# A change to a kernel

A Trainium2 kernel in raw Bass. Each change is traced through the code before it is run; then its result is given, and at the end why.

## The inputs

From the reference program:

~~~python
D_MODEL = 1024
BATCH = 1
SEQ = 256
DEPTH = 2
CHUNK = 64
Q_BLOCK = 128
D_FF = 2816
EPS = 1e-6
MLA_HEADS = 8
MLA_NOPE = 64
MLA_ROPE = 32
MLA_QK = MLA_NOPE + MLA_ROPE
MLA_V = 64
Q_LORA = 256
KV_LORA = 128
ROPE_BASE = 10000.0
RWKV_HEADS = 8
RWKV_HEAD = 64
RWKV_W = RWKV_HEADS * RWKV_HEAD
DECAY_LORA = 64
A_LORA = 64
GATE_LORA = 160
GN_EPS = 64e-5
MLA_W = MLA_HEADS * MLA_V
MIX_W = MLA_W + RWKV_W
MLA_IN = Q_LORA + KV_LORA + MLA_ROPE
RWKV_SIZES = (RWKV_W, DECAY_LORA, RWKV_W, RWKV_W, A_LORA, GATE_LORA)
RWKV_IN = sum(RWKV_SIZES)
N_IN = MLA_IN + RWKV_IN
kernel_name = 'hybrid_mla_rwkv7_macaron_encoder'
f32 = jnp.float32
_drawn_inputs = setup_inputs
def setup_inputs(seed: int = 0) -> dict:
    key = jax.random.key(seed)
    ks = jax.random.split(key, 40)
    cnt = [0]
    L = DEPTH
    def nxt():
        kk = ks[cnt[0]]
        cnt[0] += 1
        return kk
    def nrm(shape, scale):
        return jax.random.normal(nxt(), shape, jnp.float32) * scale
    def gain(shape):
        return 1.0 + nrm(shape, 0.05)
    def unif(shape, lo, hi):
        return jax.random.uniform(nxt(), shape, jnp.float32, lo, hi)
    return {
        'x': nrm((BATCH, SEQ, D_MODEL), 1.0),
        'ffn1_norm': gain((L, D_MODEL)),
        'ffn1_w_gate': nrm((L, D_MODEL, D_FF), D_MODEL ** -0.5),
        'ffn1_w_up': nrm((L, D_MODEL, D_FF), D_MODEL ** -0.5),
        'ffn1_w_down': nrm((L, D_FF, D_MODEL), D_FF ** -0.5),
        'mix_norm': gain((L, D_MODEL)),
        'w_in': nrm((L, D_MODEL, N_IN), D_MODEL ** -0.5),
        'q_lat_norm': gain((L, Q_LORA)),
        'w_q_up': nrm((L, Q_LORA, MLA_HEADS * MLA_QK), Q_LORA ** -0.5),
        'kv_lat_norm': gain((L, KV_LORA)),
        'w_kv_up': nrm((L, KV_LORA, MLA_HEADS * (MLA_NOPE + MLA_V)), KV_LORA ** -0.5),
        'q_norm': gain((L, MLA_QK)),
        'k_norm': gain((L, MLA_QK)),
        'shift_mu': unif((L, RWKV_IN), 0.0, 1.0),
        'w0': unif((L, RWKV_W), -4.0, 0.0),
        'w2': nrm((L, DECAY_LORA, RWKV_W), 0.5 * DECAY_LORA ** -0.5),
        'a0': nrm((L, RWKV_W), 0.1),
        'a2': nrm((L, A_LORA, RWKV_W), A_LORA ** -0.5),
        'g2': nrm((L, GATE_LORA, RWKV_W), GATE_LORA ** -0.5),
        'k_k': 0.85 + nrm((L, RWKV_W), 0.05),
        'k_a': gain((L, RWKV_W)),
        'r_k': nrm((L, RWKV_HEADS, RWKV_HEAD), 0.1),
        'gn_gain': gain((L, RWKV_W)),
        'gn_bias': nrm((L, RWKV_W), 0.02),
        'out_norm_mla': gain((L, MLA_W)),
        'out_norm_rwkv': gain((L, RWKV_W)),
        'w_out': nrm((L, MIX_W, D_MODEL), MIX_W ** -0.5),
        'ffn2_norm': gain((L, D_MODEL)),
        'ffn2_w_gate': nrm((L, D_MODEL, D_FF), D_MODEL ** -0.5),
        'ffn2_w_up': nrm((L, D_MODEL, D_FF), D_MODEL ** -0.5),
        'ffn2_w_down': nrm((L, D_FF, D_MODEL), D_FF ** -0.5),
    }
def setup_inputs(seed=0):
    import zlib
    import numpy as np
    out = dict(_drawn_inputs(seed))
    spreads = {}
    factors = {'k_k': 2.86, 'gn_bias': 3.239, 'ffn2_norm': 2.701}
    for name, (base, spread) in spreads.items():
        noise = np.random.default_rng([zlib.crc32(name.encode()), seed]).standard_normal(out[name].shape)
        drawn = base * np.exp(spread * noise) if base else spread * noise
        out[name] = __import__('jax').numpy.asarray(drawn.astype(out[name].dtype))
    for name, factor in factors.items():
        out[name] = (out[name] * factor).astype(out[name].dtype)
    return out
~~~

## The kernel

This version passes the check below. Parts that the changes do not touch are left out, as marked.

~~~python
from contextlib import ExitStack
import numpy as np
import concourse.bass as bass
from concourse import mybir
F32 = mybir.dt.float32
F32R = mybir.dt.float32r
BF16 = mybir.dt.bfloat16
I32 = mybir.dt.int32
ALU = mybir.AluOpType
ACT = mybir.ActivationFunctionType
AX_X = mybir.AxisListType.X
P = 128
SEQ, D, DEPTH, F = 256, 1024, 2, 2816
DT, FT = D // P, F // P
H, NOPE, ROPE, DV = 8, 64, 32, 64
QK = NOPE + ROPE
QL, KVL = 256, 128
RW, HEAD, C = 512, 64, 64
NC = SEQ // C
HP = RW // P
# ... lines 21 to 29 left out
EPS, GN_EPS = 1e-6, 64e-5
DECAY = float(np.exp(-0.5))
# ... lines 32 to 34 left out
ROWS = [("ffn1_norm", "ffn1_norm", 0, 8), ("mix_norm", "mix_norm", 0, 8), ("ffn2_norm", "ffn2_norm", 0, 8),
# ... lines 36 to 40 left out
        ("gn_gain", "gn_gain", 0, 4), ("gn_bias", "gn_bias", 0, 4),
# ... lines 42 to 46 left out
for _name, _, _, _k in ROWS:
    ROW[_name] = _n
    _n += _k
NROWS = _n
# ... lines 51 to 57 stand in the diff
NCONST = _n
def shape_constants():
    c = np.zeros((P, NCONST), np.float32)
    def put(name, a):
        lo, hi = CONST[name]
        c[:, lo:hi] = np.asarray(a, np.float32).reshape(P, hi - lo)
    i = np.arange(P)
    row, col = (i % C)[:, None], np.arange(C)[None, :]
    same = (i[:, None] // C) == (i[None, :] // C)
    put("ident", np.eye(P))
    put("ones", np.ones((P, P)))
# ... lines 69 to 74 stand in the diff
        s = 1 << k
        lev.append((row // (2 * s) == col // (2 * s)) & (row // s > col // s))
    put("level", np.concatenate(lev, 1))
    put("level1T", (row // 2 == col // 2) & (row < col))
    put("reset", np.broadcast_to((np.arange(SEQ) % C != 0)[None], (P, SEQ)))
    inv = np.float32(10000.0) ** (-np.arange(0, ROPE, 2, dtype=np.float32) / np.float32(ROPE))
    ang = np.arange(SEQ, dtype=np.float32)[:, None] * inv[None, :].astype(np.float32)
    put("cos", np.cos(ang).reshape(2, P, 16).transpose(1, 0, 2))
    put("sin", np.sin(ang).reshape(2, P, 16).transpose(1, 0, 2))
    put("tail", i >= NOPE)
# ... lines 85 to 87 left out
        self.sem, self.names, self.n = sem, names, 0
        assert len(set(names)) == len(names)
    def at(self, rnd, name):
        return rnd * len(self.names) + (self.names.index(name) + 1)
    def step(self, name):
        assert self.names[self.n % len(self.names)] == name, (name, self.names[self.n % len(self.names)])
        self.n += 1
        return 1
RW_TILES = ["gp", "wa"] + [f"{v}{i}" for v in "krv" for i in range(4)] + ["g0"]
MIX_TILES = ["q0", "q1", "kv"] + RW_TILES
MIX_BLOCKS = (["q0", "q1", "kv", "gp", "wa", "k0", "k1", "k2", "k3", "kvup", "r0", "qup0", "qup1", "r1", "r2", "r3"]
# ... lines 99 to 128 left out
def newton(prefix):
    return [f"{prefix}_{s}" for s in ("shift", "seed") + tuple(f"{x}{i}" for i in range(3) for x in ("sq", "err", "y"))]
# ... lines 131 to 136 left out
def max_steps(p):
    return [f"mask{p}", f"max{p}", f"nmax{p}"]
def pair(name):
    return [f"{name}_{b}" for b in range(2)]
MIX_V = (["prm1", "prm", "omm", "half_wa", "one_k", "half_k", "qkcol"] + NORM_V
         + ["pr_q0", "pr_q1", "pr_kv"] + tile_steps("gp") + tile_steps("wa", "lat_ms", *newton("lat")) + tile_steps("k0")
         + tile_steps("k1", "lat_n") + tile_steps("k2", "kg", "kr_m", "kr", "lat_lo") + tile_steps("k3", "kv_e")
         + tile_steps("r0", "kkms", *newton("kk"), "kkw", "lc") + tile_steps("r1", "kk", "kk2", "a_c", "b_c") + tile_steps("r2")
         + tile_steps("r3") + tile_steps("v0", "p1a0", "p1a1", "p1_0", "p1_1") + tile_steps("v1")
         + tile_steps("v2", "kmod") + tile_steps("v3", "r_c") + ["pr_g0", "t0_0", "t0_1", "sh_g0"]
         + pair("um1") + ["kss", "qkms"] + newton("qk") + ["rqs", "k_c", "tc1_0"] + pair("br") + ["tc1_1"]
         + pair("um2") + ["kn", "kx", "tc2_0"] + pair("gk") + ["tc2_1", "qg"]
# ... lines 149 to 156 stand in the diff
                   "mu_k3", "lw", "kksq", "kv_e", "mu_r0", "ksq0", "qe0", "qe1", "E", "einv", "mu_r1", "ksq", "qsq0",
# ... lines 158 to 164 stand in the diff
            + (pair("tb") if k == 1 else [])
# ... lines 166 to 172 stand in the diff
def build(nc, x, par, w, consts, out):
    with ExitStack() as ctx:
        def sb(name, shape, dt=F32):
# ... lines 176 to 178 left out
        bank = [ctx.enter_context(nc.psum_tensor(f"bank{i}", [P, 512], F32)) for i in range(8)]
# ... lines 180 to 195 left out
        root = sb("root", [P, 3, 32])
# ... lines 197 to 213 left out
        def unit(i, n=1):
            return work[:, i:i + n, :].rearrange("p u n -> p (u n)")
        def stacks(i):
            return unit(i).rearrange("p (g i) -> p g i", g=G)
# ... lines 218 to 224 stand in the diff
        AR = double(12)
        bC, kC = stacks(14), stacks(15)
        M1, M2 = (gram[:, i].rearrange("p s g i -> p g s i") for i in range(2))
        b_tok, k_tok, v_tok = (tokens[:, i] for i in range(3))
        tC, pC, uC = stacks(6), stacks(7), stacks(1)
        rec = unit(3).rearrange("p (s h i) -> p s h i", s=4, h=HP)
        yT, yN, ysc = unit(6), unit(5), unit(14)
        lat = unit(14)[:, 0:768].rearrange("p (t n) -> p t n", t=3)
        lat_sq = unit(15)[:, 0:768].rearrange("p (t n) -> p t n", t=3)
# ... lines 234 to 240 left out
        V = vals[:].rearrange("p (t h d) -> p t h d", t=2, h=H)
        prob = soft[:].rearrange("p (h k) -> p h k", h=H)
        probT = [unit(u)[:, 512 * i:512 * (i + 1)] for u in (4, 8, 0) for i in range(2)]
# ... lines 244 to 250 left out
        def con(name):
            lo, hi = CONST[name]
            return cst[:, lo:hi]
        ident = con("ident")
        def col(name, i=0):
            return prm[:, ROW[name] + i:ROW[name] + i + 1]
# ... lines 257 to 271 left out
        mix_dve, mix_act, mix_pe = Steps(sem("mix_dve"), MIX_V), Steps(sem("mix_act"),
                                                                       MIX_A), Steps(sem("mix_pe"), MIX_P)
# ... lines 274 to 388 left out
        def _(act):
# ... lines 390 to 396 left out
            def norm(st, phase, gain, between):
                def squares(i):
                    if phase:
                        act.wait_ge(x_ready, quarter(phase, i))
                    return nc.scalar.activation(xsq[:, i % 2, 512 * (i // 2):512 * (i // 2 + 1)], x_quarter(i), ACT.Square,
                                                scale=D ** -0.5, accum_out=stat[:, 192 + i:193 + i])
# ... lines 403 to 413 left out
            def ffn(l, which):
# ... lines 415 to 428 left out
                def down(f, parity):
                    tile = rnd * FT + f
                    act.wait_ge(h_steps, tile * 4 + 9)
                    nc.scalar.activation(ft[:, parity, :], gs[:, parity, :], ACT.Tanh,
                                         scale=0.5).then_inc(tanh_done, 1)
# ... lines 434 to 439 left out
            def mixing(l):
                def ahead(i):
                    name = MIX_BLOCKS[i]
                    split(mix_block(l, name), block_width(name),
                          (half_in[name], 16 * (l + 1)) if name in half_in else None)
                def mu(t):
                    i = RW_TILES.index(t) % 2
                    act.wait_ge(mix_dve.sem, mix_dve.at(l, f"pr_{t}"))
                    nc.scalar.activation(shift[:, i, 1:SEQ + 1], scaled[:, i, :], ACT.Copy,
                                         scale=col(*mu_col(t))).then_inc(mix_act.sem, mix_act.step(f"mu_{t}"))
# ... lines 450 to 456 left out
                def exps(p):
                    act.wait_ge(mix_dve.sem, mix_dve.at(l, f"nmax{p}"))
                    for t in range(2):
                        for j in range(2):
                            i, h = 4 * p + 2 * t + j, 2 * p + j
                            src = bank[2][:, P * j:P * (j + 1)] if t == 0 else bank[3][:, SEQ * j:SEQ * (j + 1)]
                            dst = prob[:, h, 0:P] if t == 0 else prob[:, h, P:3 * P]
                            ins = nc.scalar.activation(dst, src, ACT.Exp, bias=stat[:, 96 + i:97 + i],
                                                       scale=rqs[:, H * t + h:H * t + h + 1],
# ... lines 466 to 500 left out
                nc.scalar.activation(zl, zl, ACT.Identity, bias=half[:, 16:17],
                                     scale=-DECAY / 2).then_inc(mix_act.sem, mix_act.step("lw"))
                act.wait_ge(mix_dve.sem, mix_dve.at(l, "sh_k3"))
                for j in range(4):
                    ins = nc.scalar.activation(sc[:, SEQ * j:SEQ * (j + 1)], kT[:, SEQ * j:SEQ * (j + 1)], ACT.Square,
                                               scale=col("k_k", j))
# ... lines 507 to 531 left out
                nc.scalar.activation(einv, lc, ACT.Exp, scale=-1.0).then_inc(mix_act.sem, mix_act.step("einv"))
# ... lines 533 to 546 left out
                for b in range(2):
                    act.wait_ge(mix_pe.sem, mix_pe.at(l, f"gb{b}"))
                    nc.scalar.activation(M1[:, 8 * b:8 * b + 8, 0, :], bank[4 + b][:].rearrange("p (g i) -> p g i", g=8),
                                         ACT.Copy).then_inc(mix_act.sem, mix_act.step(f"m1_{b}"))
# ... lines 551 to 557 left out
                nc.scalar.activation(lora[64:96, 2, :], lora[64:96, 2, :], ACT.Tanh,
                                     scale=0.5).then_inc(mix_act.sem, mix_act.step("gs0"))
                def kept_p(k):
                    for b in range(2):
                        act.wait_ge(mix_pe.sem, mix_pe.at(l, f"p{k}_{b}"))
                        dst = solved[:, 8 * b:8 * b + 8, :] if k == LEVELS else pC[:, 8 * b:8 * b + 8, :]
                        nc.scalar.activation(dst, bank[2 + b][:].rearrange("p (g i) -> p g i", g=8),
                                             ACT.Copy).then_inc(mix_act.sem, mix_act.step(f"pc{k}_{b}"))
                def kept_tokens(name, dst):
                    for b in range(2):
                        act.wait_ge(mix_pe.sem, mix_pe.at(l, f"{name}_{b}"))
                        nc.scalar.activation(dst[:, 8 * b:8 * b + 8, :], bank[6 + b][:].rearrange("p (g i) -> p g i", g=8),
                                             ACT.Copy).then_inc(mix_act.sem, mix_act.step(f"{name}_{b}"))
                def kept_qk(m):
                    hq, s = m // 2, m % 2
                    for t in range(2):
                        act.wait_ge(mix_pe.sem, mix_pe.at(l, f"Q{m}_{t}"))
                        nc.scalar.activation(qkT[s][hq][0:QK, :, P * t:P * (t + 1)],
                                             bank[6 + t][0:QK, :].rearrange("p (h n) -> p h n", h=4), ACT.Copy,
                                             scale=qkcol[0:QK, s:s + 1]).then_inc(mix_act.sem, mix_act.step(f"Q{m}_{t}"))
# ... lines 578 to 588 left out
                act.wait_ge(mix_dve.sem, mix_dve.at(l, "rk"))
                kept_qk(2)
                kept_qk(3)
# ... lines 592 to 602 stand in the diff
                exps(1)
# ... lines 604 to 613 stand in the diff
                for i in range(2):
                    act.wait_ge(mix_pe.sem, mix_pe.at(l, f"yT{i}"))
                    for f in (2 * i, 2 * i + 1):
                        nc.scalar.activation(xhi[:, f, :], bank[2 + f][:, 0:SEQ],
                                             ACT.Copy, scale=col("out_norm_mla", f)).then_inc(mix_act.sem, mix_act.step(f"yhi{f}"))
                    for t in range(2):
                        ins = nc.scalar.activation(scrap2[:, 512 * t + SEQ * i:512 * t + SEQ * (i + 1)],
                                                   ymla[:, t, SEQ * i:SEQ * (i + 1)], ACT.Square,
# ... lines 622 to 632 stand in the diff
            act.wait_ge(once, ONCE)
            for l in range(DEPTH):
                ffn(l, 0)
# ... lines 636 to 638 left out
        def _(dve):
# ... lines 640 to 642 left out
            def split(b, width=1024):
                dve.wait_ge(hi_ready, b.number + 1)
                V_.tensor_tensor(wlo[:, b.slot, 0:width], raw[:, b.slot, 0:width],
                                 whi[:, b.slot, 0:width].bitcast(F32), ALU.subtract).then_inc(lo_ready, 1)
            def rsqrt(st, rnd, prefix, n, dst=None):
                v, y, t = (root[:, i, 0:n] for i in range(3))
                def did(name, ins):
                    ins.then_inc(st.sem, st.step(f"{prefix}_{name}"))
                    dve.wait_ge(st.sem, st.at(rnd, f"{prefix}_{name}"))
# ... lines 652 to 660 left out
            def norm(st, sta, stp, rnd, phase, gain, b0, between, before_row, residual=None):
# ... lines 662 to 664 left out
                for i in range(4):
# ... lines 666 to 669 left out
                    ins.then_inc(st.sem, st.step(f"lo{i}"))
                between()
                dve.wait_ge(sta.sem, sta.at(rnd, "sq"))
                V_.scalar_tensor_tensor(root[:, 0, 0:2], stat[:, 192:194], EPS, stat[:, 194:196], ALU.add,
                                        ALU.add).then_inc(st.sem, st.step("ms"))
                dve.wait_ge(st.sem, st.at(rnd, "ms"))
# ... lines 676 to 678 left out
                V_.tensor_copy(R[:], bank[b0][:, 0:SEQ]).then_inc(st.sem, st.step("row"))
                dve.wait_ge(st.sem, st.at(rnd, "row"))
            def parameters(l):
# ... lines 682 to 685 left out
                V_.tensor_scalar(omm[:], prm[:, m:m + MU_N], -1.0, 1.0, ALU.mult, ALU.add).then_inc(mix_dve.sem, mix_dve.step("omm"))
                V_.tensor_scalar(half[:, 0:8], prm[:, ROW["w0"]:ROW["w0"] + 8], 0.5, None,
                                 ALU.mult).then_inc(mix_dve.sem, mix_dve.step("half_wa"))
                V_.tensor_scalar(half[:, 8:12], prm[:, ROW["k_a"]:ROW["k_a"] + 4], -0.5, 1.0, ALU.mult,
                                 ALU.add).then_inc(mix_dve.sem, mix_dve.step("one_k"))
                V_.tensor_scalar(half[:, 12:16], prm[:, ROW["k_a"]:ROW["k_a"] + 4], 0.5, None,
                                 ALU.mult).then_inc(mix_dve.sem, mix_dve.step("half_k"))
                V_.tensor_tensor(qkcol[:], prm[:, ROW["q_norm"]:ROW["q_norm"] + 2], con("tail").to_broadcast((P, 2)),
                                 ALU.add).then_inc(mix_dve.sem, mix_dve.step("qkcol"))
            def ffn_residual(l, which):
                def quarter_of(i):
# ... lines 697 to 700 left out
                    V_.scalar_tensor_tensor(x_quarter(i), bank[i][:], 0.25, x_quarter(i), ALU.mult,
                                            ALU.add).then_inc(x_ready, 1)
# ... lines 703 to 748 left out
            def mixing(l):
                def ahead(i):
                    split(mix_block(l, MIX_BLOCKS[i]), block_width(MIX_BLOCKS[i]))
                def tiles(v, j):
                    return v[:, SEQ * j:SEQ * (j + 1)]
                def chunked(v):
                    return v.rearrange("p (h c i) -> p c h i", h=HP, c=NC)
# ... lines 756 to 770 left out
                def scale(t):
# ... lines 772 to 895 left out
                    V_.tensor_tensor(eight(pC, b), eight(pC, b), con("eyes").unsqueeze(1).to_broadcast((P, 8, C)),
                                     ALU.add).then_inc(mix_dve.sem, mix_dve.step(f"p1_{b}"))
# ... lines 898 to 910 left out
                upper = con("upper").rearrange("p (s i) -> p s i", s=2)
# ... lines 912 to 930 left out
                V_.tensor_tensor(stat[:, 16:32].rearrange("p (t h) -> p t h", t=2),
                                 stat[:, 16:32].rearrange("p (t h) -> p t h", t=2),
                                 stat[:, 32:34].unsqueeze(2).to_broadcast((P, 2, H)),
                                 ALU.add).then_inc(mix_dve.sem, mix_dve.step("kss"))
                dve.wait_ge(mix_dve.sem, mix_dve.at(l, "kss"))
                V_.tensor_scalar(root[:, 0, :], stat[:, 0:32], 1.0 / QK, EPS, ALU.mult,
                                 ALU.add).then_inc(mix_dve.sem, mix_dve.step("qkms"))
                dve.wait_ge(mix_dve.sem, mix_dve.at(l, "qkms"))
                rsqrt(mix_dve, l, "qk", 32)
                V_.tensor_scalar(rqs, root[:, 1, 0:16], SCALE, None, ALU.mult).then_inc(mix_dve.sem, mix_dve.step("rqs"))
                dve.wait_ge(mix_dve.sem, mix_dve.at(l, "kmod"))
                per_chunk(lambda c: V_.tensor_tensor(grouped(kC)[:, c], chunked(kmod)[:, c],
                                                     chunked(einv)[:, c], ALU.mult)).then_inc(mix_dve.sem, mix_dve.step("k_c"))
# ... lines 944 to 969 left out
                for t in range(2):
                    x1, x2 = qk[:, 0, H * t:H * (t + 1), NOPE:NOPE + 16], qk[:, 0, H * t:H * (t + 1), NOPE + 16:QK]
# ... lines 972 to 977 left out
                x1, x2 = (qk[:, 0, :, o:o + 16] for o in (NOPE, NOPE + 16))
                m4 = [v.rearrange("p t h d -> p (t h) d") for v in turning]
                V_.tensor_tensor(x1, m4[0], m4[1], ALU.subtract)
                V_.tensor_tensor(x2, m4[2], m4[3], ALU.add).then_inc(mix_dve.sem, mix_dve.step("qr"))
# ... lines 982 to 988 left out
                V_.tensor_scalar(lora[:, 1, :], lora[:, 1, :], 0.5, 0.5, ALU.mult,
                                 ALU.add).then_inc(mix_dve.sem, mix_dve.step("gs0"))
                V_.tensor_scalar(lora[64:96, 2, :], lora[64:96, 2, :], 0.5, 0.5, ALU.mult,
                                 ALU.add).then_inc(mix_dve.sem, mix_dve.step("gs1"))
                kept_t(4, 0), kept_t(4, 1)
                masked_u(5)
                def four(i):
                    return bank[i][:, 0:256].rearrange("p (h i) -> p h i", h=HP)
                def bonus_half(b):
# ... lines 998 to 1006 stand in the diff
                    if c in (1, 2):
                        bonus_half(c - 1)
# ... lines 1009 to 1012 left out
                    if c < NC - 1:
# ... lines 1014 to 1016 left out
                        if c:
                            V_.tensor_tensor(new, grown, rec[:, 2 + c % 2], ALU.add).then_inc(mix_dve.sem, mix_dve.step(f"sa{c}"))
                            dve.wait_ge(mix_dve.sem, mix_dve.at(l, f"sa{c}"))
                            grown = new
                        V_.tensor_tensor(new, grown, E_c[:, c, :, C:C + 1].to_broadcast((P, HP, HEAD)),
# ... lines 1022 to 1038 stand in the diff
                rinv = stat[:, 144:160].rearrange("p (b t j) -> p b t j", b=4, t=2)
                def normalised(i):
                    dve.wait_ge(mix_pe.sem, mix_pe.at(l, f"pv{i}"))
# ... lines 1042 to 1054 stand in the diff
                V_.tensor_copy(sc.rearrange("p (g i) -> p g i", g=16),
                               root[:, 1, 0:16].unsqueeze(2).to_broadcast((P, 16, 64))).then_inc(mix_dve.sem, mix_dve.step("gvw"))
                out0 = MIX_BLOCKS.index("out0")
                def low_part(f):
                    dve.wait_ge(mix_act.sem, mix_act.at(l, f"yhi{f}"))
                    V_.scalar_tensor_tensor(xlo[:, f, :], bank[2 + f][:, 0:SEQ],
                                            col("out_norm_mla", f), xhi[:, f, :].bitcast(F32), ALU.mult,
                                            ALU.subtract).then_inc(mix_dve.sem, mix_dve.step(f"ylo{f}"))
                low_part(0), low_part(1)
# ... lines 1064 to 1086 stand in the diff
                    V_.scalar_tensor_tensor(xlo[:, 4 + j, :], tiles(yN, j), col("out_norm_rwkv", j),
                                            xhi[:, 4 + j, :].bitcast(F32), ALU.mult,
                                            ALU.subtract).then_inc(mix_dve.sem, mix_dve.step(f"ylo{4 + j}"))
                ahead(out0 + 5)
                dve.wait_ge(mix_act.sem, mix_act.at(l, "ysq"))
                V_.tensor_tensor(root[:, 2, 0:2], stat[:, 160:162], stat[:, 162:164],
                                 ALU.add).then_inc(mix_dve.sem, mix_dve.step("yss"))
                dve.wait_ge(mix_dve.sem, mix_dve.at(l, "yss"))
                V_.tensor_scalar(root[:, 0, 0:2], root[:, 2, 0:2], 1.0 / (H * DV), EPS, ALU.mult,
                                 ALU.add).then_inc(mix_dve.sem, mix_dve.step("yms"))
# ... lines 1097 to 1099 left out
                for i in range(4):
                    V_.scalar_tensor_tensor(x_quarter(i), bank[i][:], ymr[:, i % 2:i % 2 + 1], x_quarter(i), ALU.mult,
                                            ALU.add).then_inc(mix_dve.sem, mix_dve.step(f"resm{i}"))
                ahead(out0 + 6)
                dve.wait_ge(mix_pe.sem, mix_pe.at(l, "rms"))
                V_.tensor_scalar(root[:, 0, 0:2], bank[0][:, 0:2], 1.0 / RW, EPS, ALU.mult,
                                 ALU.add).then_inc(mix_dve.sem, mix_dve.step("rms"))
# ... lines 1107 to 1120 left out
        def _(pe):
            mm = nc.tensor.matmul
# ... lines 1123 to 1126 left out
            def turn(out, in_):
                n = in_.shape[0]
                return nc.tensor.transpose(out, in_, ident[0:n, 0:n])
            def both(out, lhs, rhs, start, stop, **kw):
                for half in (LO, UP):
                    ins = mm(out[half], lhs[half], rhs[half], start=start, stop=stop, **kw)
                return ins
# ... lines 1134 to 1151 left out
            def norm_rows(st, stv, rnd, b0):
# ... lines 1153 to 1155 left out
                ins.then_inc(st.sem, st.step("rb"))
# ... lines 1157 to 1171 left out
            def ffn(l, which):
                rnd = l * 2 + which
                turn_x(l * 3 + 2 * which)
                def gate(f, parity):
# ... lines 1176 to 1181 left out
                    def row():
# ... lines 1183 to 1197 left out
                        pe.wait_ge(ffn_dve.sem, ffn_dve.at(rnd, "row"))
# ... lines 1199 to 1211 left out
            def mixing(l):
# ... lines 1213 to 1240 left out
                pe.wait_ge(mix_dve.sem, mix_dve.at(l, "row"))
# ... lines 1242 to 1306 left out
                for b in range(2):
# ... lines 1308 to 1310 left out
                    ins.then_inc(mix_pe.sem, mix_pe.step(f"gb{b}"))
# ... lines 1312 to 1319 left out
                eyes = con("eyes")
# ... lines 1321 to 1330 left out
                def fill(name):
                    for b in range(2):
                        if name in before:
                            st, what = before[name]
                            pe.wait_ge(st.sem, st.at(l, f"{what}_{b}"))
# ... lines 1336 to 1341 left out
                        if name in ("gk", "gl"):
                            c = b + (2 if name == "gl" else 0)
                            pe.wait_ge(mix_dve.sem, mix_dve.at(l, "k_c"))
                            for h in range(HP):
                                ins = both(out[:, P * h:P * (h + 1)], kC[:, 4 * c + h, :],
                                           AR[:, 4 * c + h].rearrange("p s i -> p (s i)"), True, True)
                        if name in ("tb", "tk", "tv"):
                            if name == "tk":
                                pe.wait_ge(mix_dve.sem, mix_dve.at(l, "k_c"))
                            if name == "tv":
                                pe.wait_ge(mix_dve.sem, mix_dve.at(l, "sh_v3"))
# ... lines 1353 to 1359 stand in the diff
                            for j in range(4):
                                ins = turn(out[0:QK, P * j:P * (j + 1)], qk[:, s, H * b + 4 * hq + j, :])
                        ins.then_inc(mix_pe.sem, mix_pe.step(f"{name}_{b}"))
                for k in LV:
                    for b in range(2):
# ... lines 1365 to 1367 left out
                        for j in range(8):
                            g = 8 * b + j
                            ins = both(bank[4 + b][:, 64 * j:64 * (j + 1)], M1[:, g, 0, :], tC[:, g, :], True, True)
# ... lines 1371 to 1391 left out
                def gate_tile(i):
                    if i:
                        pe.wait_ge(mix_act.sem, mix_act.at(l, f"gT{i - 1}"))
# ... lines 1395 to 1399 left out
                    mm(o, g2b[:, n], lora[0:96, 2, :], start=False, stop=True).then_inc(mix_pe.sem,
# ... lines 1401 to 1406 left out
                for c in range(NC):
# ... lines 1408 to 1431 left out
                    if c < NC - 1:
                        for h in range(HP):
                            g, o = 4 * c + h, bank[6][:, 64 * h:64 * (h + 1)]
                            both(o, k_tok[:, g, :], v_tok[:, g, :], True, False)
                            ins = both(o, b_tok[:, g, :], rec[:, 1, h, :], False, True)
                        ins.then_inc(mix_pe.sem, mix_pe.step(f"s{c}"))
                    if c == 2:
                        pe.wait_ge(mix_dve.sem, mix_dve.at(l, "bonus1"))
                    for h in range(HP):
                        g, o = 4 * c + h, y_b[:, 256 * (c % 2) + 64 * h:256 * (c % 2) + 64 * (h + 1)]
                        both(o, v_tok[:, g, :], M2[:, g, 1, :], True, False)
                        ins = both(o, rec[:, 1, h, :], M1[:, g, 1, :], False, c == 0)
                        if c:
                            ins = both(o, rec[:, 2 + c % 2, h, :], AR[:, g, 1, :], False, True)
# ... lines 1446 to 1462 stand in the diff
                    if j == 0:
                        st = mix_act if b else mix_dve
                        pe.wait_ge(st.sem, st.at(l, f"pT{3 * b + 2}"))
                        if b:
                            pe.wait_ge(st.sem, st.at(l, "pT4"))
# ... lines 1468 to 1476 stand in the diff
                    pe.wait_ge(mix_dve.sem, mix_dve.at(l, f"o{i}"))
                    for f in (2 * i, 2 * i + 1):
                        for t in range(2):
# ... lines 1480 to 1501 stand in the diff
                    attended(h)
                def output(k):
                    b = blk(f"out{k}")
                    pe.wait_ge(mix_dve.sem, mix_dve.at(l, f"ylo{max(k, 1)}"))
                    for q in range(4):
                        n, s = slice(P * (q % 2), P * (q % 2 + 1)), slice(512 * (q // 2), 512 * (q // 2 + 1))
                        ins = three(bank[4 * (k // 4) + q][:], xhi[:, k, n], xlo[:, k, n], whi[:, b.slot, s],
                                    wlo[:, b.slot, s], k % 4 == 0, k % 4 == 3, skip_group_check=True)
# ... lines 1510 to 1515 stand in the diff
                spread_heads(6).then_inc(mix_pe.sem, mix_pe.step("gvb"))
                output(1)
                output(2)
                output(3)
                pe.wait_ge(mix_dve.sem, mix_dve.at(l, "gy"))
# ... lines 1521 to 1531 left out
            def first_gains(l):
                pe.wait_ge(rows1_in, l * 16 + 16)
                turn(bank[4][:, 0:8], rows1[:]).then_inc(mix_pe.sem, mix_pe.step("prm1"))
# ... lines 1535 to 1563 left out
~~~

## The check

Each version is built for the chip and then run in the instruction-level simulator with its race detector on. The run must end, and the outputs must be finite and agree with the reference within bounds. A version can fail by a data race, a semaphore race, a deadlock, NaN or inf, wrong values, a read of memory that it has not written, or a refusal by the build. The simulator fills memory that was never written with NaN and refuses most reads of bytes that still belong to an earlier tile.

## Change 1, to the kernel above

~~~diff
--- before.py
+++ after.py
@@ -51,7 +51,7 @@
 MU_N = ROW["mu_wa"] + 1 - ROW["mu_r"]
 CONST = {}
 _n = 0
-for _name, _k in [("ident", 128), ("ones", 128), ("onesbd", 128), ("meanbd", 128), ("eyes", 64), ("upper", 128),
+for _name, _k in [("ident", 128), ("ones", 128), ("onesbd", 128), ("meanbd", 128), ("eyes", 64), ("centre", 64), ("upper", 128),
                   ("level", LEVELS * 64), ("level1T", 64), ("reset", 256), ("cos", 32), ("sin", 32), ("tail", 1)]:
     CONST[_name] = (_n, _n + _k)
     _n += _k
@@ -69,6 +69,7 @@
     put("onesbd", same)
     put("meanbd", same / HEAD)
     put("eyes", row == col)
+    put("centre", (row == col) - np.float32(1 / HEAD))
     put("upper", np.concatenate([row < col, row <= col], 1))
     lev = []
     for k in range(1, LEVELS + 1):
@@ -149,8 +150,8 @@
          + pair("um3") + pair("gl") + ["qr_m"] + pair("tc3") + ["qr"]
          + pair("um4") + ["rk", "gs0", "gs1"] + pair("tc4") + pair("um5")
          + ["x0", "u0", "s0"] + max_steps(0) + ["x1", "bonus0", "u1", "sa1", "s1"] + max_steps(1)
-         + ["ye0", "x2", "bonus1", "u2"] + max_steps(2) + ["sa2", "s2", "x3", "u3"] + max_steps(3)
-         + ["ye1", "pT1", "pT2", "yc", "rinv", "o0", "gv"] + newton("gv") + ["gvw", "ylo0", "ylo1", "o1", "ylo2", "ylo3", "gy", "gg", "gb", "gm"]
+         + ["x2", "bonus1", "u2"] + max_steps(2) + ["sa2", "s2", "x3", "u3"] + max_steps(3)
+         + ["ye0", "ye1", "pT1", "pT2", "bg", "rinv", "o0", "gv"] + newton("gv") + ["gvw", "ylo0", "ylo1", "o1", "ylo2", "ylo3", "gy", "gb"]
          + [f"ylo{4 + j}" for j in range(HP)] + ["yss", "yms"] + newton("ym")
          + [f"resm{i}" for i in range(4)] + ["rms"] + newton("rms"))
 MIX_A = (NORM_A + ["lat_sq", "mu_gp", "mu_wa", "tanh_w", "mu_k0", "mu_k1", "kpe", "kpsq", "mu_k2", "lat_hi", "tz", "ta",
@@ -158,7 +159,7 @@
                    "mu_r2", "mu_r3", "kf", "mu_v0", "m1_0", "m1_1", "qsq", "mu_v1", "mu_v2", "mu_v3", "mu_g0", "gs0"]
          + pair("tb") + pair("tv") + pair("pc1") + pair("tk") + pair("pc2") + pair("pc3")
          + pair("Q0") + pair("Q1") + pair("pc4") + pair("Q2") + pair("Q3") + pair("pc5")
-         + ["gT0", "ex0", "gT1", "ex1", "gT2", "ex2", "gT3", "pT0", "ex3", "gsq", "pT3", "pT4", "pT5", "yhi0", "yhi1", "ysq0", "yhi2", "yhi3", "ysq"]
+         + ["gT0", "ex0", "gT1", "ex1", "gT2", "ex2", "gT3", "gsq0", "pT0", "ex3", "gsq1", "pT3", "pT4", "pT5", "yhi0", "yhi1", "ysq0", "yhi2", "yhi3", "ysq"]
          + [f"yhi{4 + j}" for j in range(HP)] + ["rsq"])
 MIX_P = (["prm1", "prm", "rb", "latss", "latb", "peT", "z", "a", "kkss", "kkb", "gb0", "gb1", "tp0", "tp1", "ti0", "ti1"]
          + [x for k in LV for x in [f"u{k}_0", f"u{k}_1"]
@@ -166,7 +167,7 @@
             + [y for b in range(2) for y in (pair(FILLS[k][b]) if b < len(FILLS[k]) else [])
                + ([f"t{k}_{b}"] if k < LEVELS else []) + [f"p{k}_{b}"]]]
          + ["x0", "sc0", "u0", "gup_0", "s0", "y0", "bsum_0", "x1", "sc1", "u1", "gup_1", "s1", "y1", "bsum_1",
-            "x2", "gup_2", "u2", "sc2", "s2", "y2", "x3", "gup_3", "u3", "sc3", "y3", "pT0", "pT1", "pT2", "mean", "pv0", "pT3", "pT4", "pT5", "var",
+            "x2", "gup_2", "u2", "sc2", "s2", "y2", "x3", "gup_3", "u3", "sc3", "y3", "pT0", "pT1", "pT2", "pv0", "pT3", "pT4", "pT5", "var",
             "yT0", "pv1", "yT1", "gvb", "rms", "sum0", "sum1", "sum2"])
 def mu_col(tile):
     return {"wa": ("mu_wa", 0), "g0": ("mu_g", 0), "gp": ("mu_g2", 0)}.get(tile) or (f"mu_{tile[0]}", int(tile[1]))
@@ -218,7 +219,7 @@
         def double(i):
             return unit(i, 2).rearrange("p (g s i) -> p g s i", g=G, s=2)
         rT, kT, vT, zl, ta, lc, kk, sc, einv, kmod, gT = (unit(i) for i in range(11))
-        bonus = unit(15)
+        bonus, gain_gT = unit(15), unit(1)
         w2a2 = unit(10)[:, 0:RW]
         kf = unit(10)
         g2a = unit(11)[:, 0:RW]
@@ -592,11 +593,17 @@
                 kept_p(5)
                 def kept_gate(i):
                     act.wait_ge(mix_pe.sem, mix_pe.at(l, f"gup_{i}"))
-                    nc.scalar.activation(gT[:, SEQ * i:SEQ * (i + 1)], bank[7][:, SEQ * (i % 2):SEQ * (i % 2 + 1)],
-                                         ACT.Copy).then_inc(mix_act.sem, mix_act.step(f"gT{i}"))
+                    out = bank[7][:, SEQ * (i % 2):SEQ * (i % 2 + 1)]
+                    nc.scalar.activation(gT[:, SEQ * i:SEQ * (i + 1)], out, ACT.Copy)
+                    nc.scalar.activation(gain_gT[:, SEQ * i:SEQ * (i + 1)], out, ACT.Copy,
+                                         scale=col("gn_gain", i)).then_inc(mix_act.sem, mix_act.step(f"gT{i}"))
                 def kept_prob(i):
                     act.wait_ge(mix_pe.sem, mix_pe.at(l, f"pT{i}"))
-                    nc.scalar.activation(probT[i], bank[6 + i % 2][:], ACT.Copy).then_inc(mix_act.sem, mix_act.step(f"pT{i}"))
+                    nc.scalar.activation(probT[i], bank[(6, 7, 5, 6, 7, 1)[i]][:], ACT.Copy).then_inc(mix_act.sem, mix_act.step(f"pT{i}"))
+                def squared_y(b):
+                    act.wait_ge(mix_pe.sem, mix_pe.at(l, f"y{2 * b + 1}"))
+                    nc.scalar.activation(ysc[:, 512 * b:512 * (b + 1)], bank[b][:],
+                                         ACT.Square).then_inc(mix_act.sem, mix_act.step(f"gsq{b}"))
                 kept_gate(0)
                 exps(0)
                 kept_gate(1)
@@ -604,10 +611,10 @@
                 kept_gate(2)
                 exps(2)
                 kept_gate(3)
+                squared_y(0)
                 kept_prob(0)
                 exps(3)
-                act.wait_ge(mix_dve.sem, mix_dve.at(l, "yc"))
-                nc.scalar.activation(ysc, yT, ACT.Square).then_inc(mix_act.sem, mix_act.step("gsq"))
+                squared_y(1)
                 kept_prob(3)
                 kept_prob(4)
                 kept_prob(5)
@@ -622,11 +629,12 @@
                                                    accum_out=stat[:, 160 + 2 * i + t:161 + 2 * i + t])
                     ins.then_inc(mix_act.sem, mix_act.step("ysq" if i else "ysq0"))
                 out0 = MIX_BLOCKS.index("out0")
-                ahead(out0 + 3), ahead(out0 + 4), ahead(out0 + 5)
-                act.wait_ge(mix_dve.sem, mix_dve.at(l, "gm"))
+                ahead(out0 + 3), ahead(out0 + 4)
+                act.wait_ge(mix_dve.sem, mix_dve.at(l, "gb"))
                 for j in range(HP):
                     nc.scalar.activation(xhi[:, 4 + j, :], yN[:, SEQ * j:SEQ * (j + 1)], ACT.Copy,
                                          scale=col("out_norm_rwkv", j)).then_inc(mix_act.sem, mix_act.step(f"yhi{4 + j}"))
+                ahead(out0 + 5)
                 nc.scalar.activation(ysc, yN, ACT.Square).then_inc(mix_act.sem, mix_act.step("rsq"))
                 for i in range(out0 + 6, len(MIX_BLOCKS)):
                     ahead(i)
@@ -998,9 +1006,14 @@
                     dve.wait_ge(mix_pe.sem, mix_pe.at(l, f"bsum_{b}"))
                     s = slice(512 * b, 512 * (b + 1))
                     V_.tensor_tensor(bonus[:, s], bank[1][:], vT[:, s], ALU.mult).then_inc(mix_dve.sem, mix_dve.step(f"bonus{b}"))
+                yT_c = yT.rearrange("p (c h i) -> p c h i", c=NC, h=HP)
                 def kept_y(b):
                     dve.wait_ge(mix_pe.sem, mix_pe.at(l, f"y{2 * b + 1}"))
-                    V_.tensor_copy(yT[:, 512 * b:512 * (b + 1)], bank[b][:]).then_inc(mix_dve.sem, mix_dve.step(f"ye{b}"))
+                    dve.wait_ge(mix_act.sem, mix_act.at(l, "gT3"))
+                    for c in (2 * b, 2 * b + 1):
+                        ins = V_.tensor_tensor(yT_c[:, c], bank[b][:, 256 * (c % 2):256 * (c % 2 + 1)].rearrange(
+                            "p (h i) -> p h i", h=HP), chunked(gain_gT)[:, c], ALU.mult)
+                    ins.then_inc(mix_dve.sem, mix_dve.step(f"ye{b}"))
                 for c in range(NC):
                     dve.wait_ge(mix_pe.sem, mix_pe.at(l, f"x{c}"))
                     V_.tensor_copy(rec[:, 0], four(4)).then_inc(mix_dve.sem, mix_dve.step(f"x{c}"))
@@ -1022,17 +1035,16 @@
                                          ALU.mult).then_inc(mix_dve.sem, mix_dve.step(f"s{c}"))
                     if c < 2:
                         highest(c)
-                    if c % 2:
-                        kept_y(c // 2)
+                kept_y(0), kept_y(1)
                 for i in (1, 2):
                     dve.wait_ge(mix_pe.sem, mix_pe.at(l, f"pT{i}"))
-                    V_.tensor_copy(probT[i], bank[6 + i % 2][:]).then_inc(mix_dve.sem, mix_dve.step(f"pT{i}"))
-                dve.wait_ge(mix_dve.sem, mix_dve.at(l, "ye1"))
-                dve.wait_ge(mix_pe.sem, mix_pe.at(l, "mean"))
-                for b in range(2):
-                    s = slice(512 * b, 512 * (b + 1))
-                    ins = V_.tensor_tensor(yT[:, s], yT[:, s], bank[4 + b][:], ALU.subtract)
-                ins.then_inc(mix_dve.sem, mix_dve.step("yc"))
+                    V_.tensor_copy(probT[i], bank[(6, 7, 5, 6, 7, 1)[i]][:]).then_inc(mix_dve.sem, mix_dve.step(f"pT{i}"))
+                dve.wait_ge(mix_dve.sem, mix_dve.at(l, "bonus1"))
+                dve.wait_ge(mix_act.sem, mix_act.at(l, "gT3"))
+                for j in range(HP):
+                    ins = V_.scalar_tensor_tensor(tiles(bonus, j), tiles(bonus, j), col("gn_bias", j), tiles(gT, j), ALU.add,
+                                                  ALU.mult)
+                ins.then_inc(mix_dve.sem, mix_dve.step("bg"))
                 dve.wait_ge(mix_act.sem, mix_act.at(l, "ex3"))
                 V_.reciprocal(stat[:, 144:160], stat[:, 128:144]).then_inc(mix_dve.sem, mix_dve.step("rinv"))
                 dve.wait_ge(mix_dve.sem, mix_dve.at(l, "rinv"))
@@ -1042,13 +1054,13 @@
                     for t in range(2):
                         s = slice(SEQ * i, SEQ * (i + 1))
                         ins = V_.tensor_tensor(ymla[:, t, s].rearrange("p (b j d) -> p b j d", b=2, j=2),
-                                               bank[6 * i + t][:, s].rearrange("p (b j d) -> p b j d", b=2, j=2),
+                                               bank[4 + 2 * i + t][:, s].rearrange("p (b j d) -> p b j d", b=2, j=2),
                                                rinv[:, 2 * i:2 * i + 2, t, :].unsqueeze(3).to_broadcast((P, 2, 2, DV)),
                                                ALU.mult)
                     ins.then_inc(mix_dve.sem, mix_dve.step(f"o{i}"))
                 normalised(0)
                 dve.wait_ge(mix_pe.sem, mix_pe.at(l, "var"))
-                V_.tensor_scalar(root[:, 0, 0:16], bank[4][:, 0:16], GN_EPS, None,
+                V_.tensor_scalar(root[:, 0, 0:16], bank[0][:, 0:16], GN_EPS, None,
                                  ALU.add).then_inc(mix_dve.sem, mix_dve.step("gv"))
                 dve.wait_ge(mix_dve.sem, mix_dve.at(l, "gv"))
                 rsqrt(mix_dve, l, "gv", 16)
@@ -1064,23 +1076,15 @@
                 normalised(1)
                 low_part(2), low_part(3)
                 dve.wait_ge(mix_pe.sem, mix_pe.at(l, "gvb"))
-                for b in range(2):
-                    s = slice(512 * b, 512 * (b + 1))
-                    ins = V_.tensor_tensor(yT[:, s], yT[:, s], bank[6 + b][:], ALU.mult)
+                dve.wait_ge(mix_dve.sem, mix_dve.at(l, "ye1"))
+                for c in range(NC):
+                    spread = bank[6 + c // 2][:, 256 * (c % 2):256 * (c % 2 + 1)].rearrange("p (h i) -> p h i", h=HP)
+                    ins = V_.tensor_tensor(chunked(yN)[:, c], yT_c[:, c], spread, ALU.mult)
                 ins.then_inc(mix_dve.sem, mix_dve.step("gy"))
+                ahead(out0 + 3)
                 dve.wait_ge(mix_dve.sem, mix_dve.at(l, "gy"))
-                y_h = yT.rearrange("p (c h i) -> p h c i", c=NC, h=HP)
-                for j in range(HP):
-                    ins = V_.tensor_scalar(tiles(yN, j).rearrange("p (c i) -> p c i", c=NC), y_h[:, j],
-                                           col("gn_gain", j), col("gn_bias", j), ALU.mult, ALU.add)
-                ins.then_inc(mix_dve.sem, mix_dve.step("gg"))
-                ahead(out0 + 3)
-                dve.wait_ge(mix_dve.sem, mix_dve.at(l, "gg"))
-                dve.wait_ge(mix_dve.sem, mix_dve.at(l, "bonus1"))
+                dve.wait_ge(mix_dve.sem, mix_dve.at(l, "bg"))
                 V_.tensor_tensor(yN, yN, bonus, ALU.add).then_inc(mix_dve.sem, mix_dve.step("gb"))
-                dve.wait_ge(mix_dve.sem, mix_dve.at(l, "gb"))
-                dve.wait_ge(mix_act.sem, mix_act.at(l, "gT3"))
-                V_.tensor_tensor(yN, yN, gT, ALU.mult).then_inc(mix_dve.sem, mix_dve.step("gm"))
                 ahead(out0 + 4)
                 for j in range(HP):
                     dve.wait_ge(mix_act.sem, mix_act.at(l, f"yhi{4 + j}"))
@@ -1353,7 +1357,8 @@
                             for j in range(8):
                                 g = 8 * b + j
                                 src = {"tb": bC[:, g, :], "tk": kC[:, g, :], "tv": vT_g[:, g // HP, g % HP, :]}[name]
-                                ins = both(out[:, 64 * j:64 * (j + 1)], src, eyes, True, True)
+                                ins = both(out[:, 64 * j:64 * (j + 1)], src, con("centre") if name == "tv" else eyes, True,
+                                           True)
                         if name[0] == "Q":
                             hq, s = int(name[1]) // 2, int(name[1]) % 2
                             pe.wait_ge(mix_dve.sem, mix_dve.at(l, "qr"))
@@ -1446,17 +1451,24 @@
                     ins.then_inc(mix_pe.sem, mix_pe.step(f"y{c}"))
                     if c < 2:
                         bonus_sum(c)
+                TURNED = (6, 7, 5, 6, 7, 1)
                 def turned_prob(i):
                     b, m = i // 3, i % 3
+                    if i == 0:
+                        pe.wait_ge(mix_act.sem, mix_act.at(l, "ex1"))
                     if i == 1:
                         pe.wait_ge(mix_act.sem, mix_act.at(l, "gT3"))
-                    if i > 1:
-                        st = mix_dve if i in (3, 4) else mix_act
-                        pe.wait_ge(st.sem, st.at(l, f"pT{i - 2}"))
-                    if i == 0:
-                        pe.wait_ge(mix_act.sem, mix_act.at(l, "ex1"))
+                    if i == 2:
+                        pe.wait_ge(mix_dve.sem, mix_dve.at(l, "u3"))
+                    if i == 3:
+                        pe.wait_ge(mix_act.sem, mix_act.at(l, "pT0"))
+                    if i == 4:
+                        pe.wait_ge(mix_dve.sem, mix_dve.at(l, "pT1"))
+                    if i == 5:
+                        pe.wait_ge(mix_act.sem, mix_act.at(l, "gsq1"))
+                        pe.wait_ge(mix_dve.sem, mix_dve.at(l, "ye1"))
                     for j in range(4):
-                        ins = turn(bank[6 + i % 2][:, P * j:P * (j + 1)], prob[:, 4 * b + j, P * m:P * (m + 1)])
+                        ins = turn(bank[TURNED[i]][:, P * j:P * (j + 1)], prob[:, 4 * b + j, P * m:P * (m + 1)])
                     ins.then_inc(mix_pe.sem, mix_pe.step(f"pT{i}"))
                 def attended(h):
                     b, j = h // 4, h % 4
@@ -1468,9 +1480,9 @@
                         else:
                             pe.wait_ge(mix_act.sem, mix_act.at(l, "pT0"))
                     s, n = slice(DV * h, DV * (h + 1)), slice(P * j, P * (j + 1))
-                    mm(bank[6 * b][:, s], probT[3 * b][:, n], V[:, 0, h, :], start=True, stop=True)
-                    mm(bank[6 * b + 1][:, s], probT[3 * b + 1][:, n], V[:, 0, h, :], start=True, stop=False)
-                    ins = mm(bank[6 * b + 1][:, s], probT[3 * b + 2][:, n], V[:, 1, h, :], start=False, stop=True)
+                    mm(bank[4 + 2 * b][:, s], probT[3 * b][:, n], V[:, 0, h, :], start=True, stop=True)
+                    mm(bank[5 + 2 * b][:, s], probT[3 * b + 1][:, n], V[:, 0, h, :], start=True, stop=False)
+                    ins = mm(bank[5 + 2 * b][:, s], probT[3 * b + 2][:, n], V[:, 1, h, :], start=False, stop=True)
                     if j == 3:
                         ins.then_inc(mix_pe.sem, mix_pe.step(f"pv{b}"))
                 def turned_out(i):
@@ -1480,22 +1492,22 @@
                             ins = turn(bank[2 + f][:, P * t:P * (t + 1)],
                                        ymla[:, t, P * f:P * (f + 1)])
                     ins.then_inc(mix_pe.sem, mix_pe.step(f"yT{i}"))
+                def variances(b):
+                    pe.wait_ge(mix_act.sem, mix_act.at(l, f"gsq{b}"))
+                    pe.wait_ge(mix_dve.sem, mix_dve.at(l, "ye0"))
+                    for j in range(4 * b, 4 * b + 4):
+                        ins = mm(bank[0][:, 2 * j:2 * j + 2], ysc[:, P * j:P * (j + 1)], con("meanbd")[:, 0:P:64],
+                                 start=True, stop=True)
+                    return ins
                 turned_prob(0), turned_prob(1), turned_prob(2)
-                pe.wait_ge(mix_dve.sem, mix_dve.at(l, "ye1"))
-                for b in range(2):
-                    ins = mm(bank[4 + b][:], con("meanbd"), yT[:, 512 * b:512 * (b + 1)], start=True, stop=True)
-                ins.then_inc(mix_pe.sem, mix_pe.step("mean"))
+                variances(0)
                 for h in range(4):
                     attended(h)
                 pe.wait_ge(mix_act.sem, mix_act.at(l, "ex3"))
                 keep_clock(2, 4)
                 for i in range(3, 6):
                     turned_prob(i)
-                pe.wait_ge(mix_act.sem, mix_act.at(l, "gsq"))
-                for j in range(8):
-                    ins = mm(bank[4][:, 2 * j:2 * j + 2], ysc[:, P * j:P * (j + 1)], con("meanbd")[:, 0:P:64],
-                             start=True, stop=True)
-                ins.then_inc(mix_pe.sem, mix_pe.step("var"))
+                variances(1).then_inc(mix_pe.sem, mix_pe.step("var"))
                 turned_out(0)
                 keep_clock(5, 4)
                 for h in range(4, 8):
@@ -1510,6 +1522,7 @@
                         if k == 7 and q < 3:
                             ins.then_inc(mix_pe.sem, mix_pe.step(f"sum{q}"))
                     ins.then_inc(w_used, 1)
+                pe.wait_ge(mix_dve.sem, mix_dve.at(l, "gv"))
                 output(0)
                 turned_out(1)
                 pe.wait_ge(mix_dve.sem, mix_dve.at(l, "gvw"))
~~~

### Trace

**Step 1. The hunks.**
1. `CONST`: 64 new columns "centre".
2. `put("centre", ...)`: identity minus 1/64.
3. `MIX_V`: `ye0` moves behind `max_steps(3)`; `yc`, `gg`, `gm` go; `bg` comes.
4. `MIX_A`: `gsq` becomes `gsq0`, `gsq1`.
5. `MIX_P`: `mean` goes.
6. `gain_gT = unit(1)`, the unit of `kT` and `uC`.
7. ACT: `kept_gate` reads bank 7 twice; `kept_prob` uses banks (6,7,5,6,7,1); `squared_y` reads banks 0, 1 into `ysc`.
8. ACT order: `squared_y(0)` before `pT0`, `squared_y(1)` after `ex3`.
9. ACT: waits on `gb`; `ahead(out0 + 5)` moves later.
10. DVE `kept_y`: multiplies bank b by `gain_gT` into `yT`.
11. DVE: both `kept_y` after the loop; `bg` rewrites `bonus`.
12. `normalised` reads banks 4+2i+t; `gv` reads bank 0.
13. `gy` writes `yN`; `gb` adds `bonus`.
14. PE "tv" uses `centre`.
15. `turned_prob`: new banks and waits.
16. `attended`: banks 4+2b, 5+2b.
17. `variances(b)` into bank 0; the mean matmul goes.
18. PE waits on `gv` before `output(0)`.

**Step 2. Step lists.** DVE code order: loop, `ye0`, `ye1`, `pT1`, `pT2`, `bg`, `rinv`, `o0`, `gv`, ..., `gy`, `gb`, as listed. ACT: `gT3`, `gsq0`, `pT0`, `ex3`, `gsq1`, `pT3`. PE: `pT0..2`, `pv0`, `pT3..5`, `var`; `variances(0)` carries no step. The asserts in `step` hold.

**Step 3. Arithmetic.** y is linear in v through `v_tok`, so centring v per head over 64 channels centres y. `bonus` uses `vT`, which stays uncentred. The result is y·gain·g·rstd + (bonus + bias)·g, the old product expanded. `ysc` still holds squares of centred y in (c h i) order, and `chunked` gives `gain_gT` and `yN` the matching view. The values agree.

**Step 4. Operands and names.** `kept_y` and `gy` take one PSUM input each; `bg` takes two SBUF tensors and a pointer column, all from partition 0. `gain_gT` tile i is written in `kept_gate(i)`, and `kept_y` waits on `gT3`, which sits on the last such write. `uC` shares unit 1; its last reader is a level matmul that precedes `gup_0` on PE, and `kept_gate(0)` waits on `gup_0`. The SBUF total cannot be formed; growth is 256 bytes a partition.

**Step 5. Cycles.** PE `variances(0)` needs `gsq0` (needs `y1`) and `ye0` (needs `y1`, `gT3`, the DVE loop up to `max_steps(3)`, which needs `sc3`, issued before `y3`). PE `pT5` needs `gsq1` (needs `y3`, `ex3`) and `ye1`. ACT `ex3` needs `nmax3`, ahead of `ye0`. ACT `pT3` needs PE `pT3`, which needs `pv0`, hence DVE `pT2`, which needs PE `pT2`, issued earlier. No printed wait closes a cycle. The slot counting behind the moved `ahead(out0 + 5)` is left out.

**Step 6. Banks of the transposes.** `pT0` into bank 6 keeps its old wait. `pT1` into bank 7 waits on `gT3`, now on the second read of bank 7. `pT2` into bank 5 waits on `u3`; the DVE line that reads for `u3` is left out. `pT3` (bank 6) waits on ACT `pT0`, `pT4` (bank 7) on DVE `pT1`. `pT5` (bank 1) waits on both readers, `gsq1` and `ye1`. Each printed reader is covered.

**Step 7. Banks of `attended`.** b=0 writes banks 4 and 5, columns 0..255, after a wait on DVE `pT2`. That count lies beyond `x3`, the copy out of `four(4)`, and is itself the read of bank 5. b=1 writes banks 6, 7 after ACT `pT5` and `pT4`. `gv` lies after `o0`, and the new PE wait on `gv` protects bank 0 from `output(0)`; bank 1 is covered by the wait on ACT `pT5` in `attended(4)`. The body of `keep_clock(2, 4)` and `keep_clock(5, 4)` is left out. Nothing printed collides here.

**Step 8. Bank 0, PE against the readers.** `variances(0)` writes columns 0..7 after `gsq0` and `ye0`; `variances(1)` writes columns 8..15 after `gsq1`; `gv` waits on `var`. Ordered.

**Step 9. Bank 0, ACT against DVE.** Formerly only `kept_y` read the y banks. Now two engines do:
- ACT: `act.wait_ge(mix_pe.sem, mix_pe.at(l, f"y{2 * b + 1}"))`, then `activation(ysc[...], bank[b][:], ACT.Square)`.
- DVE: `dve.wait_ge(mix_pe.sem, ... f"y{2 * b + 1}")`, `dve.wait_ge(mix_act.sem, mix_act.at(l, "gT3"))`, then `tensor_tensor(yT_c[:, c], bank[b][:, ...])`.

Does `ye0` follow `gsq0`? Its ACT wait is `gT3`, one count below `gsq0` in `MIX_A`. No wait on `gsq0` or later stands before it in the printed DVE lines; the first is `ex3`, after `bg`. Does `gsq0` follow `ye0`? The last printed DVE wait on ACT before it is `nmax2` in `exps(2)`, and through `gup_3` it knows only what PE waited on before `u3`; all of that lies below `ye0`. An indirect chain fails too: `ye0` needs `y1`, `sc3` and `u3`, and PE waits on `gsq0` only in `variances(0)`, after `pT2`. So both reads cover all 128 partitions of bank 0 unordered, and both are released around `gT3`. The Trainium skill, PSUM — Partial Sum Buffer, states that a ScalarE read and a VectorE read on one bank and quadrant at once collide, raising an error and returning wrong data to the readers. This is a bank conflict in layer 0.

**Step 10. Bank 1.** `squared_y(1)` follows `exps(3)`, which waits on `nmax3`, below `ye0` and `ye1`. `kept_y(1)` waits on `y3` and `gT3`, below `gsq1`. Both wait on `y3` and read bank 1 whole, with no edge either way: the same conflict a second time.

**Step 11. SBUF writes moved.** `ysc` is unit 14, also `bC`, whose printed reader is the "tb" fill; `gsq0` waits on `y1`, later on PE. `yT` is unit 6, also `tC`, read by the level matmuls before `y1`. `yN` (unit 5) is first written at `gy`, after `gvb`. These close.

**Step 12. `bg` on `bonus`.** It waits on `bonus1` and `gT3`, and `gb` waits on `gy` and `bg`. `bonus_half` fills both halves before. Of the dropped DVE waits, those on `ye1`, `gg` and `gb` have replacements: `gy` now waits on `ye1` itself, and ACT waits on `gb` before reading `yN`; the one on `mean` goes with its matmul. The `rsq` write of `ysc` follows `gb`, which is beyond `var`. Closed.

**Step 13. Weighing.** The lists match, the arithmetic holds and no cycle appears. The write-against-read hazards on the reassigned banks are closed by printed waits. What stays open on every schedule is the missing order between `squared_y(b)` on ACT and `kept_y(b)` on DVE, first on bank 0, then on bank 1. Both accesses are reads, so the failure rests on the bank rule and not on a byte hazard; the Trainium skill does not say how the detector treats that pair, but the check counts a PSUM bank conflict as a race. The forecast is a data race reported on bank 0 between `gsq0` and `ye0` in layer 0.

Verdict before the run: it fails with a data race (chance of passing: 30 in 100).

### Result

The version failed with a data race.

~~~text
PsumBankConflict: PSUM bank conflict (core 0): DVE READ(bank0) and the earlier Activation READ(bank0) both use PSUM bank 0, partitions 0-31, and nothing orders them: the earlier instruction is Activation instruction #287 and engine DVE is only synchronized with Activation instructions through #286.
Prior Instruction I-988 : ACT Activation wait:S[mix_pe]>=77 out=[dt.float32@work_set+14336:[[16384, 128], [1, 512]]] in=[dt.float32@bank0_set:[[512, 128], [1, 512]], 0, 1, 0] func=ActivationFunctionType.Square  update:S[mix_act]++1
Current Instruction I-2427 : DVE TensorTensor wait:S[mix_act]>=73 out=[dt.float32@work_set+6144:[[16384, 128], [1, 256]]] in=[dt.float32@bank0_set:[[512, 128], [1, 256]], dt.float32@work_set+1024:[[16384, 128], [256, 4], [1, 64]]] op=AluOpType.mult 
~~~

## Trying a fix

Step 9 found this fault. Activation I-988 (#287, waiting `mix_pe`>=77) is `gsq0`; DVE I-2427, waiting `mix_act`>=73, is `kept_y(0)`, its wait on `gT3` reaching only #286. Waiting on `gsq{b}` supplies the edge, and also mends bank 1 from step 10.

~~~diff
--- before.py
+++ after.py
@@ -1010,5 +1010,5 @@
                 def kept_y(b):
                     dve.wait_ge(mix_pe.sem, mix_pe.at(l, f"y{2 * b + 1}"))
-                    dve.wait_ge(mix_act.sem, mix_act.at(l, "gT3"))
+                    dve.wait_ge(mix_act.sem, mix_act.at(l, f"gsq{b}"))
                     for c in (2 * b, 2 * b + 1):
                         ins = V_.tensor_tensor(yT_c[:, c], bank[b][:, 256 * (c % 2):256 * (c % 2 + 1)].rearrange(
~~~

`gsq0` and `gsq1` both follow `gT3` in `MIX_A`, so `gain_gT` stays covered while the two reads of each bank become ordered. The new risk is a cycle: `gsq1` needs `ex3`, but `nmax3` comes before `ye0` on DVE, and ACT `pT0` needs only PE `pT0`, which waits on `ex1`. None closes. Step counts and space stay the same. A hidden fault around the left-out lines, such as `keep_clock`, remains possible. Chance of passing: 85 in 100.

The patched version passed the check.

The run confirms the one-line patch in the simulator; it was not run on a chip. It cures the fault, since both pairs of readers now have a real order, and `gain_gT` stays covered because `gsq0` and `gsq1` follow `gT3`. It gives up overlap: `ye1`, and the DVE copies `pT1` and `pT2` behind it, now wait for `pT0`, `ex3` and `gsq1` on ACT. The bank 1 edge was not tested alone.

## Why change 1 failed

The deciding rule stands in the Trainium skill, PSUM — Partial Sum Buffer: two engines on one bank and quadrant at once collide, reads against reads included. Before the change, the Square read `yT` in SBUF after `yc`, and `kept_y` was the only printed reader of the y values in banks 0 and 1. On a chip, overlapping reads would raise `PSUM_COLLISION` and return wrong data.

The trace in hindsight. The forecast was right. Step 9 holds and decided it, naming the pair and the one-count gap between `gT3` and `gsq0`. The result settles the doubt of step 13: the detector reports read against read on one bank. Step 10's bank 1 conflict was never reported by itself, since the run stopped at bank 0; the patched version orders that pair too. Steps 5, 6 and 7 rested on left-out lines (slot counting, the `u3` reader, `keep_clock`), and so did step 9's claim about the PE waits before `u3`; the patched version passed with those lines unchanged.

To carry over. When a change adds a ScalarE or VectorE access to a PSUM bank, such as a read that used to go to an SBUF copy, list every other engine that reads or writes the same bank and quadrant. Check that semaphores order those accesses against each other, directly or through a chain of waits. A shared wait on the producing matmul does not order two readers.
